# A change to a kernel

A Trainium2 kernel in raw Bass. Each change is traced through the code before it is run; then its result is given, and at the end why.

## The inputs

From the reference program:

~~~python
D_MODEL = 1024
BATCH = 1
SEQ = 1024
DEPTH = 1
GRID_W = 64
CTX_LEN = 256
D_MIX = D_MODEL
D_MLSTM = D_MIX // 2
D_CONV = D_MIX - D_MLSTM
M_HEADS = 4
V_DIM = D_MLSTM // M_HEADS
QK_DIM = V_DIM // 2
D_QK = M_HEADS * QK_DIM
N_GATES = 4 * M_HEADS
CHUNK = 128
CONV_WIDTH = 31
N_EXPERTS = 64
TOP_K = 8
D_EXPERT = D_MODEL // 4
D_SHARED = D_EXPERT
ROUTE_SCALE = 2.5
EXPERT_BLOCK = 128
EPS = 1e-6
IN_SPLITS = (D_QK, 2 * D_QK, 2 * D_QK + D_MLSTM, 2 * D_QK + 2 * D_MLSTM,
             2 * D_QK + 2 * D_MLSTM + N_GATES, 2 * D_QK + 2 * D_MLSTM + N_GATES + D_CONV)
D_IN = 2 * D_QK + 2 * D_MLSTM + N_GATES + 2 * D_CONV
CHUNK_2 = 64
LEFT_CHUNKS = 8
BAND = LEFT_CHUNKS + 1
ATTN_HEADS = 8
HEAD_DIM = 64
D_ATTN = ATTN_HEADS * HEAD_DIM
MAX_REL = 256
REL_FUTURE = CHUNK_2 - 1
N_REL = REL_FUTURE + MAX_REL + 1
D_SSM = D_MODEL // 2
SSM_GROUP = 16
SSM_GROUPS = D_SSM // SSM_GROUP
SSM_STATE = 64
STEP_MIN = 0.001
STEP_MAX = 0.1
N_BRANCH = 2
N_GROUPS = 4
TOP_K_2 = 2
def setup_inputs(seed=0):
    out = dict(first_inputs(seed))
    for name, value in second_inputs(seed + 1).items():
        if name != "x":
            out[name + "_2"] = value
    return out
def setup_inputs(seed=0):
    import zlib
    import numpy as np
    out = dict(_drawn_inputs(seed))
    spreads = {}
    factors = {'conv_ln_b': 2.819,
     'mix_norm_gain_2': 3.657,
     'b_gate_2': 8.0,
     'q_gain_2': 8.0,
     'k_gain_2': 5.985,
     'rel_bias_2': 5.44,
     'ssm_lambda_re_2': 64.0,
     'ssm_log_step_2': 18.887,
     'ssm_b_re_2': 31.728,
     'ssm_b_im_2': 24.624,
     'ssm_c_re_2': 28.848,
     'ssm_c_im_2': 24.952,
     'b_glu_2': 23.275,
     'group_bias_2': 46.705,
     'expert_bias_2': 33.413,
     'ssm_lambda_im_2': 6.289,
     'ffn_norm_gain_2': 4.721}
    for name, (base, spread) in spreads.items():
        noise = np.random.default_rng([zlib.crc32(name.encode()), seed]).standard_normal(out[name].shape)
        drawn = base * np.exp(spread * noise) if base else spread * noise
        out[name] = jnp.asarray(drawn.astype(out[name].dtype))
    for name, factor in factors.items():
        out[name] = (out[name] * factor).astype(out[name].dtype)
    return out
~~~

## The kernel

This version passes the check below. Parts that the changes do not touch are left out, as marked.

~~~python
import math
from contextlib import ExitStack
import concourse.bass as bass
from concourse import mybir
F32 = mybir.dt.float32
F32R = mybir.dt.float32r
I32 = mybir.dt.int32
ACT = mybir.ActivationFunctionType
ALU = mybir.AluOpType
AX_X = mybir.AxisListType.X
P = 128
D = 1024
KD = D // P
T = 1024
# ... lines 15 to 37 left out
        self.sem, self.n = nc.alloc_semaphore(name), 0
    def then(self, ins):
        self.n += 1
        return ins.then_inc(self.sem, 1)
# ... lines 42 to 51 left out
    sb = lambda name, shape, dt=F32: nc.alloc_sbuf_tensor(name, shape, dt)
    s.psum = nc.alloc_psum_tensor("psum", [P, 8 * 512], F32)
    s.bank = [s.psum[:, i * 512:(i + 1) * 512] for i in range(8)]
    s.ident = sb("ident", [P, P])
# ... lines 56 to 64 left out
    s.x_at = -(-nc.sbuf_base // 32) * 32
# ... lines 66 to 81 left out
def sem(s, name):
    s.sems.append(s.nc.alloc_semaphore(name))
    return s.sems[-1]
# ... lines 85 to 203 left out
        self.s, self.at, self.slots, self.part, self.gain_row = s, at, slots, part, gain_row
# ... lines 205 to 207 left out
    def load(self, pool):
        A, s = self.s.A, self.s
        src = A["w_ada"][0].rearrange("(h k p) n -> h p k n", p=P, h=2)
        for h in range(2):
            c0 = (2 + 3 * h) * D
            pool.dma_start(s.gpost[:, h, :], A["b_ada"][0:1, c0:c0 + D].to_broadcast([P, D])).then_inc(self.rows_in, 16)
        n_gain = 0
        for q in range(2 * self.TILES):
            j, kh = divmod(q, 2)
            if q >= 2:
                pool.wait_ge(self.ada_used, q - 1)
            c0 = 2 * D + j * 512
            pool.dma_start(self.slots[q % 2], src[kh][:, :, c0:c0 + 512]).then_inc(self.ada_in[q % 2], 16)
            if kh == 0 and (2 + j // 2) % 3 == 2:
                if n_gain:
                    pool.wait_ge(self.finished, n_gain if n_gain < 3 else self.TILES - 1)
                name = ("g_post_mix", "g_post_ffn")[n_gain // 2]
                pool.dma_start(self.gain_row[:, :], A[name][0:1, (j % 2) * 512:(j % 2) * 512 + 512].to_broadcast([P, 512])).then_inc(self.gain_in, 16)
                n_gain += 1
# ... lines 227 to 232 left out
        to = self.part[:, j % 2, :]
# ... lines 234 to 265 left out
def stage_norm(s, name, src, n_tiles, dst, gain, shift, loaded=None, rows_to=None, sums=None, keep=None):
# ... lines 267 to 273 left out
        normed, turned, moved_a, moved_v = (sem(s, f"{name}_{x}") for x in ("normed", "turned", "moved_a", "moved_v"))
# ... lines 275 to 342 left out
        turned, moved_a, moved_v, kept, src_kept, shift_set = (sem(s, f"{name}_{x}") for x in ("turned", "moved_a", "moved_v", "kept", "src_kept", "shift_set"))
# ... lines 344 to 427 left out
    for j, before in reversed(list(enumerate((8, 10, 12, 14, 16, 18, 42, 45)))):
# ... lines 429 to 436 left out
    for kind, _, _ in plan:
        count[kind in by_act] += 1
        place.append(count[kind in by_act])
# ... lines 440 to 442 left out
        w_in = A["w_in"][0].rearrange("(k p) n -> p k n", p=P)
# ... lines 444 to 460 left out
                def load(slot, c0, signal, to=0, n=512):
                    for k in range(0, KD, 4):
                        sp.dma_start(ring[:, slot, k:k + 4, to:to + n], w_in[:, k:k + 4, c0:c0 + n]).then_inc(signal, 16)
# ... lines 464 to 676 left out
    sb = lambda name, shape: s.mixer.enter_context(nc.sbuf_tensor(name, shape, F32))
# ... lines 678 to 694 left out
    s.E, s.EM, s.MX, s.EI, s.EN, s.WS, s.EA = (sb(n, [P, STEPS, 2, H1]) for n in ("E", "EM", "MX", "EI", "EN", "WS", "EA"))
    s.M = sb("M", [P, STEPS + 1, 2, H1])
    s.NMT = sb("NMT", [NCOL, P])
def stage_mlstm(s):
# ... lines 699 to 709 left out
    with nc.sbuf_tensor("neg_mask", [P, 2, P], F32) as neg_mask, \
# ... lines 711 to 720 left out
        with nc.Block() as block:
# ... lines 722 to 790 left out
            def _(act):
# ... lines 792 to 800 left out
                for u, (j, d, h) in enumerate(units):
# ... lines 802 to 804 left out
                    if v >= 0:
# ... lines 806 to 808 left out
                        act.activation(inter[:, v % 2, :], s.bank[2 + v % 2][:, 256:256 + W], ACT.Copy,
                                       scale=s.EI[:, j, d, h:h + 1]).then_inc(inter_ready, 1)
# ... lines 811 to 865 left out
def stage_mix(s):
    nc, A = s.nc, s.A
    N = 512
    with nc.sbuf_tensor("sqh", [P, NT, D_V], F32) as sqh, nc.sbuf_tensor("norm_g", [P, D_V], F32) as norm_g, \
# ... lines 870 to 872 left out
        h_ready, turned, moved_v, moved_a = (sem(s, f"x_{x}") for x in ("h_ready", "turned", "moved_v", "moved_a"))
        mean_done, centred, squared, var_done, y_inv, y_root, y_ready = (sem(s, f"x_{x}") for x in ("mean_done", "centred", "squared", "var_done", "y_inv", "y_root", "y_ready"))
# ... lines 875 to 959 left out
class Post:
    def __init__(self, s, name, y, post, stack, loaded=None, x_back=None):
# ... lines 962 to 964 left out
        self.ss = stack.enter_context(s.nc.sbuf_tensor(f"{name}_pss", [P, NT], F32))
        self.summed, self.inverted, self.rooted, self.scaled, self.x_summed = (
            sem(s, f"{name}_p_{x}") for x in ("summed", "inverted", "rooted", "scaled", "x_summed"))
        self.added = [sem(s, f"{name}_p_added_{x}") for x in ("v", "p")]
    def scalar(self, act, t):
        one = self.ss[:, t:t + 1]
# ... lines 971 to 986 left out
    def vector(self, dve, t):
        one = self.ss[:, t:t + 1]
# ... lines 989 to 999 left out
def stage_out(s, name, src_T, src_low, w_src, post, x_src=None, bias_src=None, src_high=None):
    nc = s.nc
    with ExitStack() as stack:
        sb = lambda n, shape: stack.enter_context(nc.sbuf_tensor(f"{name}_{n}", shape, F32))
        with nc.sbuf_tensor(f"{name}_w_low", [P, KD, D], F32) as w_low:
            pass
        w, w_high = sb("w", [P, KD, D]), sb("w_high", [P, KD, D])
# ... lines 1007 to 1012 left out
        w_in = [sem(s, f"{name}_w_in{i}") for i in range(KD // 2)]
# ... lines 1014 to 1017 left out
        R = lambda ap: ap.bitcast(F32R)
# ... lines 1019 to 1022 left out
        with nc.Block() as block:
            @block.sync
            def _(sp):
                src = w_src.rearrange("(k p) n -> p k n", p=P)
# ... lines 1027 to 1076 left out
            def _(dve):
                for k in range(0, KD, 2):
                    src_part(dve, k)
                    dve.wait_ge(w_cut, k // 2 + 1)
                    dve.tensor_tensor(R(w_low[:, k:k + 2, :]), w[:, k:k + 2, :], w_high[:, k:k + 2, :], ALU.subtract).then_inc(w_ready, 1)
# ... lines 1082 to 1085 left out
                for i in range(2 * NT):
                    t, n = divmod(i, 2)
                    dve.wait_ge(done, i + 1)
                    if inline and n == 0 and t >= SLOTS:
                        dve.wait_ge(inline.added[t % 2], (t - SLOTS) // 2 + 1)
                    cols = slice(n * 512, (n + 1) * 512)
                    other = b[:, cols] if bias_src is not None else s.x[:, t, cols]
                    to = y[:, t % SLOTS, cols] if post is not None else s.x[:, t, cols]
# ... lines 1094 to 1098 left out
class Moe:
    def __init__(self, s, name, E, K, F):
        self.name, self.E, self.K, self.F = name, E, K, F
        self.NB = T * K // P + E
        nc = s.nc
# ... lines 1104 to 1129 stand in the diff
    with nc.sbuf_tensor("w_router", [P, KD, E], F32) as w, nc.sbuf_tensor("b_router", [P, E], F32) as b, \
            nc.sbuf_tensor("score", [P, NT, E], F32) as score, nc.sbuf_tensor("biased", [P, NT, E], F32) as biased, \
            nc.sbuf_tensor("rest", [P, NT, E], F32) as rest, nc.sbuf_tensor("top", [P, NT, 8], F32) as top, \
            nc.sbuf_tensor("wsum", [P, NT], F32) as wsum:
        w_in, logits_done, scored = sem(s, "r_w_in"), sem(s, "r_logits_done"), sem(s, "r_scored")
        with nc.Block() as block:
            @block.sync
            def _(sp):
                sp.dma_start(w[:, :, :], A["w_router"][0].rearrange("(p k) e -> p k e", p=P)).then_inc(w_in, 16)
                sp.dma_start(b[:, :], A["b_router"][0:1, :].to_broadcast([P, E])).then_inc(w_in, 16)
                shared.load(sp)
            @block.tensor
            def _(pe):
                pe.wait_ge(w_in, 32)
# ... lines 1144 to 1149 left out
            def _(act):
                act.wait_ge(logits_done, 1)
                act.activation(score[:, :, :], s.bank[0][:, :].rearrange("p (t e) -> p t e", e=E), ACT.Sigmoid).then_inc(scored, 1)
# ... lines 1153 to 1169 left out
def stage_dispatch(s, mo, gate, mask, start, idx_g, idx_s, row_w, side=None):
    nc = s.nc
    E, K, NB, name = mo.E, mo.K, mo.NB, mo.name
    with nc.sbuf_tensor(f"{name}_key", [P, NT, E], F32) as key, nc.sbuf_tensor(f"{name}_blocks", [P, E], F32) as blocks, \
            nc.sbuf_tensor(f"{name}_before", [P, NT + 1, E], F32) as before, nc.sbuf_tensor(f"{name}_ends", [P, E + 1], F32) as ends, \
            nc.sbuf_tensor(f"{name}_base", [P, E], F32) as base, nc.sbuf_tensor(f"{name}_keys", [P, NT, 8], F32) as keys, \
            nc.sbuf_tensor(f"{name}_dest", [P, NT, K], I32) as dest, nc.sbuf_tensor(f"{name}_pair", [P, NT, K, 3], F32) as pair, \
            nc.sbuf_tensor(f"{name}_hit", [P, E], F32) as hit, nc.sbuf_tensor(f"{name}_tok_i", [P, NT], I32) as tok_i, \
            nc.sbuf_tensor(f"{name}_empty_i", [P, P], I32) as empty_i, nc.sbuf_tensor(f"{name}_empty", [P, P, 3], F32) as empty, \
            nc.sbuf_tensor(f"{name}_back", [P, P, 3], F32) as back:
        ranks_done, keys_ready, empty_ready, table_set = (sem(s, f"{name}_{x}") for x in ("ranks_done", "keys_ready", "empty_ready", "table_set"))
        scattered, read_back, turned, iotas = (sem(s, f"{name}_{x}") for x in ("scattered", "read_back", "tab_turned", "iotas"))
        with nc.Block() as block:
            @block.gpsimd
# ... lines 1184 to 1190 stand in the diff
                    for k in range(K):
                        pool.indirect_dma_start(mo.table, bass.IndirectOffsetOnAxis(ap=dest[:, t, k:k + 1], axis=0),
                                                pair[:, t, k, :], None, bounds_check=NB * P - 1).then_inc(scattered, 16)
            @block.sync
            def _(sp):
                sp.wait_ge(empty_ready, 1)
                sp.dma_start(mo.table.rearrange("(b s) c -> b (s c)", s=P),
                             empty[0:NB, :, :].rearrange("b s c -> b (s c)")).then_inc(table_set, 16)
                for e in range(2):
                    mo.load(sp, e, e)
# ... lines 1201 to 1206 left out
            def _(pe):
                pe.matmul(s.bank[0][:, 0:NT * E], s.tri_le[:, :], mask[:, :, :].rearrange("p t e -> p (t e)"), start=True, stop=True)
                pe.matmul(s.bank[1][:, 0:NT * E], s.ones[:, :], mask[:, :, :].rearrange("p t e -> p (t e)"), start=True, stop=True).then_inc(ranks_done, 1)
# ... lines 1210 to 1212 left out
                for c in range(3):
                    last = pe.transpose(s.bank[2][:, c * P:c * P + NB], back[0:NB, :, c], s.ident[0:NB, 0:NB])
                last.then_inc(turned, 1)
            @block.scalar
            def _(act):
                if side:
                    side.scalar(act)
# ... lines 1220 to 1226 stand in the diff
                    for k in range(K):
                        c.then(dve.tensor_copy(pair[:, :, k, col], tok_i[:, :]))
                c.wait(dve)
                dve.tensor_copy(empty[:, :, 1], empty_i[:, :]).then_inc(empty_ready, 1)
                dve.wait_ge(ranks_done, 1)
                c.then(dve.memset(ends[:, 0:1], 0.0))
                c.then(dve.memset(blocks[:, :], 1.0))
                c.then(dve.memset(before[:, 0, :], 0.0))
                c.link(dve, dve.tensor_copy(before[:, 1:NT + 1, :], s.bank[1][:, 0:NT * E].rearrange("p (t e) -> p t e", t=NT)))
                for t in range(2, NT + 1):
                    c.link(dve, dve.tensor_tensor(before[:, t, :], before[:, t, :], before[:, t - 1, :], ALU.add))
# ... lines 1238 to 1246 left out
                for t in range(NT):
# ... lines 1248 to 1252 left out
                    dve.sem_inc(keys_ready, 1)
                    if side and t in side.AFTER:
                        side.multiply(dve, side.AFTER.index(t))
                if side:
                    side.vector(dve)
# ... lines 1258 to 1266 stand in the diff
    E, F, NB, name = mo.E, mo.F, mo.NB, mo.name
    KF = F // P
    R = lambda ap: ap.bitcast(F32R)
    with ExitStack() as stack:
# ... lines 1271 to 1296 stand in the diff
            with eng.Fori(0, E // 4 - 1) as ep:
                end = None
                for b in range(4):
                    end = one(4 * ep + b, b, ep, False, end)
            end = None
            for b in range(4):
                end = one(E - 4 + b, b, E // 4 - 1, b == 3, end)
# ... lines 1304 to 1315 stand in the diff
                    pool.tensor_copy(ig_now[:, :], idx_g[:, bass.ds(g, 1)]).then_inc(ig_set, 1)
                    pool.wait_ge(ig_set, g + 1)
# ... lines 1318 to 1464 stand in the diff
                        cut(e + 1, (b + 1) % 4)
                    lo = first_block(dve, e) if lo is None else lo
                    hi = first_block(dve, e + 1)
# ... lines 1468 to 1478 stand in the diff
    def __init__(self, s, mo, buffers):
        tensor = lambda n, shape: buffers.enter_context(s.nc.sbuf_tensor(n, shape, F32))
        self.s, self.mo = s, mo
        self.ws, self.wsd = tensor("ws", [P, 2, KD, F1]), tensor("wsd", [P, self.KF, D])
        self.silu, self.hid, self.y = tensor("sh_silu", [P, 2, 512]), tensor("sh_hid", [P, self.KF, T]), tensor("sh_y", [P, self.Y, D])
        self.w_in, self.gu_done, self.silu_ready, self.hid_ready, self.down_done, self.moved = (
            sem(s, f"sh_{x}") for x in ("w_in", "gu_done", "silu_ready", "hid_ready", "down_done", "moved"))
        self.stored = [sem(s, f"sh_stored{i}") for i in range(self.Y)]
    def load(self, sp):
        A = self.s.A
        for i, n in enumerate(("ws_gate", "ws_up")):
            src = A[n][0].rearrange("(p k) f -> p k f", p=P)
            sp.dma_start(self.ws[:, i, :, :], src).then_inc(self.w_in, 16)
        sp.dma_start(self.wsd[:, :, :], A["ws_down"][0].rearrange("(k p) d -> p k d", p=P)).then_inc(self.w_in, 16)
    def store(self, sp):
        for t in range(NT):
            sp.wait_ge(self.moved, 2 * (t + 1))
            sp.dma_start(self.mo.acc[t * P:(t + 1) * P, :], self.y[:, t % self.Y, :]).then_inc(self.stored[t % self.Y], 16)
        for slot in range(self.Y):
            sp.wait_ge(self.stored[slot], 16 * NT // self.Y)
    def tensor(self, pe):
        s, KF = self.s, self.KF
        pe.wait_ge(self.w_in, 48)
# ... lines 1502 to 1510 left out
        for i in range(2 * NT):
# ... lines 1512 to 1519 left out
            last.then_inc(self.down_done, 1)
    def scalar(self, act):
        for i in range(2 * self.KF):
            act.wait_ge(self.gu_done, 2 * i + 1)
# ... lines 1524 to 1526 left out
    def multiply(self, dve, i):
        n, f = divmod(i, self.KF)
        dve.wait_ge(self.gu_done, 2 * i + 2)
# ... lines 1530 to 1532 left out
    def vector(self, dve):
        for i in range(2 * NT):
            t, n = divmod(i, 2)
            dve.wait_ge(self.down_done, i + 1)
# ... lines 1537 to 1539 left out
def ffn1(s):
    nc, A = s.nc, s.A
    mo = Moe(s, "moe1", E1, TOP1, F1)
    gain, shift = (lambda k: s.mod[:, 3, k, 0:1]), (lambda k: s.mod[:, 2, k, 0:1])
    x_kept = nc.dram_tensor("x1_kept", (T, D), F32, kind="Internal").ap()
    stage_norm_rows(s, "norm_f", s.hT, gain, shift, mo.rows, x_kept)
# ... lines 1546 to 1553 stand in the diff
            shared = Shared(s, mo, routing)
            stage_route1(s, mo, gate, mask, shared)
            stage_dispatch(s, mo, gate, mask, start, idx_g, idx_s, row_w, shared)
        stage_experts(s, mo, start, idx_g, idx_s, row_w)
    with ExitStack() as stack:
        acc = stack.enter_context(nc.sbuf_tensor("acc_tok", [P, NT, D], F32))
        acc_in = [sem(s, f"acc1_in{t}") for t in range(NT)]
        x_back = [sem(s, f"x1_back{t}") for t in range(NT)]
        post = Post(s, "post_f", acc, 1, stack, x_back=x_back)
        with nc.Block() as block:
            @block.sync
            def _(sp):
                for t in range(NT):
                    sp.dma_start(acc[:, t, :], mo.acc[t * P:(t + 1) * P, :]).then_inc(acc_in[t], 16)
# ... lines 1568 to 1590 left out
N_REL = FUTURE + MAX_REL + 1
REXT = P - 1 + KEYS
GRP, SG, SP_ = 32, 16, 64
GG = GRP // 2
# ... lines 1595 to 1600 left out
class RelativeBias:
    LO = P - 1 - FUTURE
    def __init__(self, s, stack):
        self.s = s
        self.ext = s.nc.dram_tensor("rel_ext", (H2, REXT + 1), F32, kind="Internal")
        self.tile = stack.enter_context(s.nc.sbuf_tensor("bias2", [P, H2, KEYS], F32))
        self.row = stack.enter_context(s.nc.sbuf_tensor("rext", [H2, REXT + 1], F32))
        self.rel_in, self.ext_ready, self.stored, self.loaded = (sem(s, f"b_{x}") for x in ("rel_in", "ext_ready", "stored", "loaded"))
    def load(self, sp):
        sp.dma_start(self.row[:, self.LO:self.LO + N_REL], self.s.A["rel_bias_2"][0]).then_inc(self.rel_in, 16)
    def spread(self, sp):
# ... lines 1612 to 1614 left out
        src = self.ext.ap()
# ... lines 1616 to 1618 left out
    def extend(self, dve):
        row, lo, hi = self.row, self.LO, self.LO + N_REL
# ... lines 1621 to 1627 left out
class SsmParameters:
    LRE, LIM, STEP, MAG, ANG, SH, CH, AR, AI, FR, FI, T0, T1, T2, M8, NR = range(16)
    def __init__(self, s, stack):
        self.s = s
        sb = lambda name, shape: stack.enter_context(s.nc.sbuf_tensor(name, shape, F32))
# ... lines 1633 to 1660 left out
    def load(self, sp):
        A = self.s.A
        sp.dma_start(self.lam[:, 0, :], A["ssm_lambda_re_2"][0].rearrange("(g two) p -> g (two p)", two=2)).then_inc(self.ins, 16)
        sp.dma_start(self.lam[:, 1, :], A["ssm_lambda_im_2"][0].rearrange("(g two) p -> g (two p)", two=2)).then_inc(self.ins, 16)
        sp.dma_start(self.step2[:, :], A["ssm_log_step_2"][0].rearrange("(g two) -> g two", two=2)).then_inc(self.ins, 16)
        for r, n in enumerate(("ssm_b_re_2", "ssm_b_im_2")):
            sp.dma_start(self.B[:, r, :, :], A[n][0].rearrange("(g two) p c -> (two p) g c", two=2)).then_inc(self.b_in, 16)
        for r, n in enumerate(("ssm_c_re_2", "ssm_c_im_2")):
            src = A[n][0].rearrange("(g two) c p -> g c two p", two=2)
            for g in range(GG):
                q = (g % 8) * SG
                sp.dma_start(self.X[q:q + SG, 2 * r + g // 8, :].rearrange("c (two p) -> c two p", two=2), src[g]).then_inc(self.c_in, 16)
# ... lines 1673 to 1714 left out
        for part in TWO_PI:
# ... lines 1716 to 1752 left out
        for _ in range(3):
# ... lines 1754 to 1760 left out
def stage_qkv(s, qT, kT, v_tok, q_tok, k_tok, bias, ssm):
# ... lines 1762 to 1764 left out
    with nc.sbuf_tensor("w2_ring", [P, 2, KD, 512], F32) as ring, nc.sbuf_tensor("qk_ss", [P, 2, NT * H2], F32) as ss:
        w_ready = [sem(s, f"a_w{i}") for i in range(3)]
        done, copied_v, copied_a, squared, inverted, rooted = (sem(s, f"a_{x}") for x in ("done", "copied_v", "copied_a", "squared", "inverted", "rooted"))
        normed, turned, moved_v, moved_a = (sem(s, f"a_{x}") for x in ("normed", "turned", "moved_v", "moved_a"))
# ... lines 1769 to 1870 left out
        scored, biased, maxed, exped, turned, moved, attended, taken = (sem(s, f"t_{x}") for x in ("scored", "biased", "maxed", "exped", "turned", "moved", "attended", "taken"))
# ... lines 1872 to 1966 left out
        sb = lambda name, shape: ctx.enter_context(nc.sbuf_tensor(name, shape, F32))
# ... lines 1968 to 1983 left out
        sb = lambda name, shape: ctx.enter_context(nc.sbuf_tensor(name, shape, F32))
# ... lines 1985 to 2072 left out
    V, WT, TM, EC, ES, MG, R, SP, dskip = (t[n] for n in ("V", "WT", "TM", "EC", "ES", "MG", "R", "SP", "dskip"))
# ... lines 2074 to 2082 left out
    loc_done, rotated, sp_ready, y_done, y_ready, gelu_ready = (sem(s, f"u_{x}") for x in ("loc_done", "rotated", "sp_ready", "y_done", "y_ready", "gelu_ready"))
# ... lines 2084 to 2208 left out
        sb = lambda name, shape: ctx.enter_context(nc.sbuf_tensor(name, shape, F32))
# ... lines 2210 to 2216 left out
        t["R"] = sb("ssm_R", [P, 2, GG, NCH])
        t["rot"] = sb("ssm_rot", [P, 512])
        stage_ssm(s, t, yT)
def stage_branches(s, yaT, ysT, mT):
    nc, A = s.nc, s.A
    with nc.sbuf_tensor("h_high", [P, KD, T], F32) as h_high, nc.sbuf_tensor("gw_high", [P, 2, KD, 2, P], F32) as w_high, \
            nc.sbuf_tensor("wb_ring", [P, 2, KD, P], F32) as wb, \
            nc.sbuf_tensor("branch_sig", [P, 2, 2, 512], F32) as sig, nc.sbuf_tensor("branch_tmp", [P, 2, 512], F32) as tmp:
        w, w_low = (x[:, 0:4, :].rearrange("p a n -> p (a n)").rearrange("p (q k b c) -> p q k b c", q=2, k=KD, b=2)
# ... lines 2226 to 2231 left out
        R = lambda ap: ap.bitcast(F32R)
        with nc.Block() as block:
# ... lines 2234 to 2243 left out
            def _(pe):
                for i in range(2 * KD):
# ... lines 2246 to 2258 left out
                    for b in range(2):
                        for k in range(KD):
                            if i == 0 and b == 0:
                                pe.wait_ge(h_low_ready, k + 1)
                            high, low = R(w_high[:, m % 2, k, b, :]), R(w_low[:, m % 2, k, b, :])
# ... lines 2264 to 2269 left out
            def _(act):
                def cut(m):
                    act.wait_ge(w_ready[m % 2], 48 * (m // 2 + 1))
                    if m >= 2:
                        act.wait_ge(merged, 2 * (m - 1))
                    act.activation(R(w_high[:, m % 2]), w[:, m % 2], ACT.Copy).then_inc(w_cut, 1)
# ... lines 2276 to 2310 left out
def stage_route2(s, mo, gate, mask):
    nc, A = s.nc, s.A
    NL = NG2 + E2
    with nc.sbuf_tensor("w_r2", [P, KD, NL], F32) as w, nc.sbuf_tensor("b_r2", [P, NL], F32) as b, \
# ... lines 2315 to 2319 left out
        w_in, logits_done, to_exp, exped = (sem(s, f"q_{x}") for x in ("w_in", "logits_done", "to_exp", "exped"))
        one = lambda x, n: x.rearrange("p (t o) -> p t o", o=1).to_broadcast([P, NT, n])
        with nc.Block() as block:
# ... lines 2323 to 2343 left out
            def _(dve):
# ... lines 2345 to 2375 left out
                dve.sem_inc(to_exp, 1)
# ... lines 2377 to 2382 left out
                L(dve.tensor_tensor(gate[:, :, :], gate[:, :, :], one(sums[:, 0, :], E2), ALU.mult))
def ffn2(s):
    nc, A = s.nc, s.A
    mo = Moe(s, "moe2", E2, TOP2, F2)
    v = VEC["ffn_norm_gain_2"]
    gain = lambda k: s.vec[:, v + k:v + k + 1]
    stage_norm_rows(s, "norm_g", s.hT, gain, None, mo.rows, mo.acc)
    out_stored = sem(s, "out_stored")
# ... lines 2391 to 2398 stand in the diff
            stage_dispatch(s, mo, gate, mask, start, idx_g, idx_s, row_w)
        stage_experts(s, mo, start, idx_g, idx_s, row_w)
    with nc.Block() as block:
        @block.sync
        def _(sp):
            sp.dma_start(s.out[0], mo.acc[0:T, :]).then_inc(out_stored, 16)
            sp.wait_ge(out_stored, 16)
def block2(s):
    nc, A = s.nc, s.A
    x_kept = nc.dram_tensor("x2_kept", (T, D), F32, kind="Internal").ap()
# ... lines 2409 to 2451 left out
~~~

## The check

Each version is built for the chip and then run in the instruction-level simulator with its race detector on. The run must end, and the outputs must be finite and agree with the reference within bounds. A version can fail by a data race, a semaphore race, a deadlock, NaN or inf, wrong values, a read of memory that it has not written, or a refusal by the build. The simulator fills memory that was never written with NaN and refuses most reads of bytes that still belong to an earlier tile. The race detector takes semaphore waits and drains, with what follows from them, as order. Queue order serves between TensorE's matmuls and transposes, except in the row-tile case below; on another engine it does not order a compute instruction's write after an earlier compute instruction's read, whatever the distance. It also counts as data races, when nothing orders them, two engines on one PSUM bank and 32-partition quadrant, reads included; two matmuls from different row tiles of one tiling mode into one bank and quadrant; and two Pool instructions in which different Q7 cores both read or both write the same 16 partitions, the cores being counted from each operand's start partition. A wait on an engine's compute instruction covers its earlier compute instructions. Most reads of SBUF or PSUM bytes last written under another tensor's name are refused, padding included.

## Change 1, to the kernel above

~~~diff
--- before.py
+++ after.py
@@ -1104,26 +1104,28 @@
         self.rows = nc.dram_tensor(f"{name}_rows", (T, D), F32, kind="Internal").ap()
         self.acc = nc.dram_tensor(f"{name}_acc", (T + P, D), F32, kind="Internal").ap()
         self.table = nc.dram_tensor(f"{name}_table", (self.NB * P, 3), F32, kind="Internal").ap()
-    N_LOAD, RAW, HIGH = 3, 4, 2
+    RAW, HIGH = 4, 2
     GATE, UP, DOWN = slice(0, 2048), slice(2048, 4096), slice(4096, 6144)
     def hold_weights(self, s, buffers, w_gate, w_up, w_down):
         self.buffers = buffers
-        self.raw, self.low = [], []
-        self.w_in = [sem(s, f"{self.name}_w_in{r}") for r in range(self.RAW)]
+        self.raw_at = -(-s.nc.sbuf_base // 32) * 32
+        self.raw = []
+        self.gu_in = [sem(s, f"{self.name}_gu_in{r}") for r in range(self.RAW)]
+        self.dn_in = [sem(s, f"{self.name}_dn_in{r}") for r in range(self.RAW)]
         self.sources = (w_gate, w_up, w_down)
         for r in range(2):
             self.add_slot(s, r)
     def add_slot(self, s, r):
-        with s.nc.sbuf_tensor(f"{self.name}_low{r}", [P, 6144], F32) as low:
-            pass
-        self.low.append(low)
         self.raw.append(self.buffers.enter_context(s.nc.sbuf_tensor(f"{self.name}_raw{r}", [P, 6144], F32)))
+    def load_gate_up(self, sp, e, r):
+        for part, src in zip((self.GATE, self.UP), self.sources):
+            sp.dma_start(self.raw[r][:, part], src[bass.ds(e, 1), :, :].rearrange("o (p k) f -> p (o k f)", p=P)).then_inc(self.gu_in[r], 16)
+    def load_down(self, sp, e, r):
+        sp.dma_start(self.raw[r][:, self.DOWN].rearrange("p (k d) -> p k d", d=D),
+                     self.sources[2][bass.ds(e, 1), :, :].rearrange("o (k p) d -> p (o k) d", p=P)).then_inc(self.dn_in[r], 16)
     def load(self, sp, e, r):
-        w_gate, w_up, w_down = self.sources
-        for part, src in ((self.GATE, w_gate), (self.UP, w_up)):
-            sp.dma_start(self.raw[r][:, part], src[bass.ds(e, 1), :, :].rearrange("o (p k) f -> p (o k f)", p=P)).then_inc(self.w_in[r], 16)
-        sp.dma_start(self.raw[r][:, self.DOWN].rearrange("p (k d) -> p k d", d=D),
-                     w_down[bass.ds(e, 1), :, :].rearrange("o (k p) d -> p (o k) d", p=P)).then_inc(self.w_in[r], 16)
+        self.load_gate_up(sp, e, r)
+        self.load_down(sp, e, r)
 def stage_route1(s, mo, gate, mask, shared):
     nc, A = s.nc, s.A
     E = mo.E
@@ -1184,7 +1186,8 @@
             def _(pool):
                 pool.iota(tok_i[:, :], pattern=[[P, NT]], base=0, channel_multiplier=1).then_inc(iotas, 1)
                 pool.iota(empty_i[:, :], pattern=[[1, P]], base=T, channel_multiplier=0).then_inc(iotas, 1)
-                pool.iota(idx_s[:, 0:1], pattern=[[0, 1]], base=T, channel_multiplier=1).then_inc(iotas, 1)
+                pool.iota(idx_s[:, 0:2], pattern=[[0, 2]], base=T, channel_multiplier=1).then_inc(iotas, 1)
+                pool.iota(idx_s[:, NB + 2:NB + 3], pattern=[[0, 1]], base=T, channel_multiplier=1).then_inc(iotas, 1)
                 pool.wait_ge(table_set, 16)
                 for t in range(NT):
                     pool.wait_ge(keys_ready, t + 1)
@@ -1220,7 +1223,7 @@
             @block.vector
             def _(dve):
                 c = s.dve_c
-                dve.wait_ge(iotas, 3)
+                dve.wait_ge(iotas, 4)
                 c.then(dve.memset(empty[:, :, 0], float(T)))
                 c.then(dve.memset(empty[:, :, 2], 0.0))
                 for col in range(2):
@@ -1258,9 +1261,9 @@
                 dve.wait_ge(turned, 1)
                 c.then(dve.memset(idx_g[:, NB:NB + 2], T))
                 c.then(dve.tensor_copy(idx_g[:, 0:NB], s.bank[2][:, 0:NB]))
-                c.then(dve.tensor_copy(idx_s[:, 1:NB + 1], s.bank[2][:, P:P + NB]))
-                c.then(dve.memset(row_w[:, 0:1], 0.0))
-                c.then(dve.tensor_copy(row_w[:, 1:NB + 1], s.bank[2][:, 2 * P:2 * P + NB]))
+                c.then(dve.tensor_copy(idx_s[:, 2:NB + 2], s.bank[2][:, P:P + NB]))
+                c.then(dve.memset(row_w[:, 0:2], 0.0))
+                c.then(dve.tensor_copy(row_w[:, 2:NB + 2], s.bank[2][:, 2 * P:2 * P + NB]))
                 c.wait(dve)
 def stage_experts(s, mo, start, idx_g, idx_s, row_w):
     nc = s.nc
@@ -1271,26 +1274,30 @@
         sb = lambda n, shape, dt=F32: stack.enter_context(nc.sbuf_tensor(f"{name}_{n}", shape, dt))
         for r in range(2, mo.RAW):
             mo.add_slot(s, r)
-        raw, low, w_in = mo.raw, mo.low, mo.w_in
-        high = [nc.alloc_sbuf_tensor_at(f"{name}_high{h}", [P, 6144], F32, offset=s.x_at + h * 6144 * 4) for h in range(mo.HIGH)]
-        xg, y_blk = sb("xg", [P, D]), sb("y_blk", [P, D])
+        raw, RAW = mo.raw, mo.RAW
+        low = nc.alloc_sbuf_tensor_at(f"{name}_low", [P, RAW * 6144], F32, offset=mo.raw_at)
+        high = nc.alloc_sbuf_tensor_at(f"{name}_high", [P, mo.HIGH * 4096], F32, offset=s.x_at)
+        high_down = nc.alloc_sbuf_tensor_at(f"{name}_high_down", [P, RAW * 2048], F32, offset=s.x_at + mo.HIGH * 4096 * 4)
+        xg = sb("xg", [P, D])
+        y_at = -(-nc.sbuf_base // 32) * 32
+        y_blk = [sb(f"y_blk{q}", [P, D]) for q in range(2)]
+        both_y_blk = nc.alloc_sbuf_tensor_at(f"{name}_both_y_blk", [P, 2 * D], F32, offset=y_at)
         xg_high, xg_low = sb("xg_high", [P, KD, P]), sb("xg_low", [P, KD, P])
         silu, hid = sb("silu", [P, F]), sb("hid", [P, F])
         hid_high, hid_low = sb("hid_high", [P, KF, P]), sb("hid_low", [P, KF, P])
-        ig_now, is_now = sb("ig_now", [P, 1], I32), sb("is_now", [P, 1], I32)
+        ig_now, is_now = sb("ig_now", [P, 1], I32), [sb(f"is_now{q}", [P, 1], I32) for q in range(2)]
         gathered, turned, xh_ready, xl_ready = (sem(s, f"{name}_{x}") for x in ("gathered", "turned", "xh_ready", "xl_ready"))
         gu_done, silu_ready, hid_ready, hid_turned = (sem(s, f"{name}_{x}") for x in ("gu_done", "silu_ready", "hid_ready", "hid_turned"))
-        hh_ready, hl_ready, down_done, y_ready, added = (sem(s, f"{name}_{x}") for x in ("hh_ready", "hl_ready", "down_done", "y_ready", "added"))
+        hh_ready, hl_ready, down_done, y_ready = (sem(s, f"{name}_{x}") for x in ("hh_ready", "hl_ready", "down_done", "y_ready"))
+        added = [sem(s, f"{name}_added{q}") for q in range(2)]
         w_high, w_low = sem(s, f"{name}_w_high"), sem(s, f"{name}_w_low")
-        ig_set, is_set, blank, y_zero, by_zero = (sem(s, f"{name}_{x}") for x in ("ig_set", "is_set", "blank", "y_zero", "by_zero"))
+        ig_set, is_set, blank, y_zero, banks_zero = (sem(s, f"{name}_{x}") for x in ("ig_set", "is_set", "blank", "y_zero", "banks_zero"))
         ig_seen, y_seen, w_seen = (sem(s, f"{name}_{x}") for x in ("ig_seen", "y_seen", "w_seen"))
         HEAD = 1
         bgu, bh, bx = s.bank[0], s.bank[2], s.bank[4:6]
         by = s.bank[6:8]
         both_y = s.psum[:, 6 * 512:8 * 512]
-        gate_up = lambda t, k: t[:, 0:4096].rearrange("p (u k f) -> p u k f", u=2, k=KD)[:, :, k, :]
-        down = lambda t, f, n: t[:, 4096 + f * D + n * 512:4096 + f * D + (n + 1) * 512]
-        PARTS = (mo.GATE, mo.UP, mo.DOWN)
+        of_k = lambda ap, k: ap.rearrange("p (u k f) -> p u k f", u=2, k=KD)[:, :, k, :]
         def first_block(eng, e):
             return eng.value_load(start[0:1, bass.ds(e, 1)], min_val=0, max_val=NB)
         def experts(eng, one):
@@ -1304,12 +1311,15 @@
         with nc.Block() as block:
             @block.sync
             def _(sp):
-                for e in range(2, mo.RAW):
+                for e in range(2, RAW):
                     mo.load(sp, e, e)
                 with sp.Fori(1, E // 4) as ep:
                     for b in range(4):
-                        sp.wait_ge(down_done, first_block(sp, 4 * ep + b - 3) + HEAD)
-                        mo.load(sp, 4 * ep + b, b)
+                        after = first_block(sp, 4 * ep + b - 3)
+                        sp.wait_ge(gu_done, after + HEAD)
+                        mo.load_gate_up(sp, 4 * ep + b, b)
+                        sp.wait_ge(down_done, after + 1 + HEAD)
+                        mo.load_down(sp, 4 * ep + b, b)
             @block.gpsimd
             def _(pool):
                 def gather(g):
@@ -1318,147 +1328,160 @@
                     pool.sem_inc(ig_seen, 1)
                     pool.indirect_dma_start(xg[:, :], None, mo.rows, bass.IndirectOffsetOnAxis(ap=ig_now[:, 0:1], axis=0),
                                             bounds_check=T - 1, oob_is_err=False).then_inc(gathered, 16)
-                def scatter(g):
-                    pool.wait_ge(added, 16 * (g + 1))
-                    pool.tensor_copy(is_now[:, :], idx_s[:, bass.ds(g, 1)]).then_inc(is_set, 1)
-                    pool.wait_ge(is_set, g + 1)
-                    pool.wait_ge(y_ready, g + 1)
+                def scatter(c, q, before, ready):
+                    pool.wait_ge(added[q], 16 * (before + 1 + q))
+                    pool.tensor_copy(is_now[q][:, :], idx_s[:, bass.ds(c, 1)]).then_inc(is_set, 1)
+                    pool.wait_ge(is_set, c + 1)
+                    pool.wait_ge(y_ready, ready)
                     pool.sem_inc(y_seen, 1)
-                    pool.indirect_dma_start(mo.acc, bass.IndirectOffsetOnAxis(ap=is_now[:, 0:1], axis=0), y_blk[:, :], None,
-                                            compute_op=ALU.add).then_inc(added, 16)
-                def one(g):
-                    scatter(g)
-                    pool.wait_ge(turned, 2 * (g + 2))
-                    pool.wait_ge(gathered, 16 * (g + 2))
-                    gather(g + 2)
-                def expert(e, b, ep, last, lo):
-                    lo = first_block(pool, e) if lo is None else lo
-                    hi = first_block(pool, e + 1)
-                    with pool.Fori(lo, hi) as g:
-                        one(g)
-                    return hi
+                    pool.indirect_dma_start(mo.acc, bass.IndirectOffsetOnAxis(ap=is_now[q][:, 0:1], axis=0), y_blk[q][:, :], None,
+                                            compute_op=ALU.add).then_inc(added[q], 16)
                 pool.memset(xg[:, :], 0.0).then_inc(blank, 1)
-                pool.memset(y_blk[:, :], 0.0).then_inc(y_zero, 1)
+                pool.memset(y_blk[0][:, :], 0.0).then_inc(y_zero, 1)
                 pool.wait_ge(blank, 1)
                 gather(0)
                 pool.wait_ge(y_zero, 1)
-                pool.dma_start(mo.acc[T:T + P, :], y_blk[:, :]).then_inc(added, 16)
+                pool.dma_start(mo.acc[T:T + P, :], y_blk[0][:, :]).then_inc(added[0], 16)
+                pool.sem_inc(added[1], 32)
                 pool.wait_ge(turned, 2)
                 pool.wait_ge(gathered, 16)
                 gather(1)
-                experts(pool, expert)
                 end = first_block(pool, E)
-                scatter(end)
-                pool.wait_ge(gathered, 16 * (end + 2))
-                pool.wait_ge(added, 16 * (end + 2))
+                pairs = end >> 1
+                with pool.Fori(0, pairs) as j:
+                    for q in range(2):
+                        g = 2 * j + q
+                        pool.wait_ge(turned, 2 * (g + 2))
+                        pool.wait_ge(gathered, 16 * (g + 2))
+                        gather(g + 2)
+                        scatter(g, q, j, g + 1)
+                scatter(2 * pairs, 0, pairs, 2 * pairs + 1)
+                scatter(2 * pairs + 1, 1, pairs, 2 * pairs + 2)
+                scatter(2 * pairs + 2, 0, pairs + 1, end + 2)
+                pool.wait_ge(gathered, 32 * (pairs + 1))
+                pool.wait_ge(added[0], 16 * (pairs + 3))
+                pool.wait_ge(added[1], 16 * (pairs + 3))
             @block.tensor
             def _(pe):
-                for counter in (gu_done, down_done):
+                slot_before = pe.alloc_register(f"{name}_slot_before")
+                for counter in (gu_done, down_done, hid_turned):
                     pe.sem_inc(counter, HEAD)
-                def turn(k):
-                    last = pe.transpose(bx[k // 4][:, (k % 4) * P:(k % 4 + 1) * P], xg[:, k * P:(k + 1) * P], s.ident[:, :])
-                    if k % 4 == 3:
-                        last.then_inc(turned, 1)
-                def one(g, r, h, e):
-                    w_hi, w_lo = high[h], low[r]
+                def turn():
+                    for k in range(KD):
+                        last = pe.transpose(bx[k // 4][:, (k % 4) * P:(k % 4 + 1) * P], xg[:, k * P:(k + 1) * P], s.ident[:, :])
+                        if k % 4 == 3:
+                            last.then_inc(turned, 1)
+                def down(g, r):
+                    pe.wait_ge(y_ready, g + 1)
+                    pe.wait_ge(hh_ready, g + 1)
+                    pe.wait_ge(hl_ready, g + 1)
+                    for f in range(KF):
+                        for n in range(2):
+                            w_hi = R(high_down[:, bass.ds(r * 2048 + (f * D + n * 512), 512)])
+                            w_lo = R(low[:, bass.ds(r * 6144 + (4096 + f * D + n * 512), 512)])
+                            pe.matmul(by[n][:, :], R(hid_high[:, f, :]), w_hi, start=(f == 0), stop=False)
+                            pe.matmul(by[n][:, :], R(hid_high[:, f, :]), w_lo, start=False, stop=False)
+                            last = pe.matmul(by[n][:, :], R(hid_low[:, f, :]), w_hi, start=False, stop=(f == KF - 1))
+                    last.then_inc(down_done, 1)
+                def one(g, b):
+                    w_hi, w_lo = high[:, (b % 2) * 4096:(b % 2 + 1) * 4096], low[:, b * 6144:b * 6144 + 4096]
+                    r = pe.snap(slot_before, min_val=0, max_val=RAW - 1)
                     pe.wait_ge(xh_ready, 2 * (g + 1))
                     pe.wait_ge(xl_ready, 2 * (g + 1))
                     to = bgu.rearrange("p (u f) -> p u f", u=2)
                     for k in range(KD):
                         x_hi, x_lo = R(xg_high[:, k, :]), R(xg_low[:, k, :])
-                        pe.matmul(to, x_hi, R(gate_up(w_hi, k)), start=(k == 0), stop=False)
-                        pe.matmul(to, x_hi, R(gate_up(w_lo, k)), start=False, stop=False)
-                        last = pe.matmul(to, x_lo, R(gate_up(w_hi, k)), start=False, stop=(k == KD - 1))
+                        pe.matmul(to, x_hi, R(of_k(w_hi, k)), start=(k == 0), stop=False)
+                        pe.matmul(to, x_hi, R(of_k(w_lo, k)), start=False, stop=False)
+                        last = pe.matmul(to, x_lo, R(of_k(w_hi, k)), start=False, stop=(k == KD - 1))
                     last.then_inc(gu_done, 1)
                     pe.wait_ge(gathered, 16 * (g + 2))
-                    for k in range(6):
-                        turn(k)
+                    turn()
+                    down(g, r)
                     pe.wait_ge(hid_ready, g + 1)
                     for f in range(KF):
                         last = pe.transpose(bh[:, f * P:(f + 1) * P], hid[:, f * P:(f + 1) * P], s.ident[:, :])
                     last.then_inc(hid_turned, 1)
-                    for k in range(6, KD):
-                        turn(k)
-                    pe.wait_ge(y_ready, g + 1)
-                    pe.wait_ge(w_low, 3 * e + 3)
-                    pe.wait_ge(hh_ready, g + 1)
-                    for f in range(KF):
-                        for n in range(2):
-                            pe.matmul(by[n][:, :], R(hid_high[:, f, :]), R(down(w_hi, f, n)), start=(f == 0), stop=False)
-                            pe.matmul(by[n][:, :], R(hid_high[:, f, :]), R(down(w_lo, f, n)), start=False, stop=False)
-                    pe.wait_ge(hl_ready, g + 1)
-                    for f in range(KF):
-                        for n in range(2):
-                            last = pe.matmul(by[n][:, :], R(hid_low[:, f, :]), R(down(w_hi, f, n)), start=False, stop=(f == KF - 1))
-                    last.then_inc(down_done, 1)
+                    pe.reg_mov(slot_before, b)
                 def expert(e, b, ep, last, lo):
                     lo = first_block(pe, e) if lo is None else lo
                     hi = first_block(pe, e + 1)
-                    pe.wait_ge(w_low, 3 * e + 2)
+                    pe.wait_ge(w_low, 3 * e + 3)
                     pe.sem_inc(w_seen, 1)
                     with pe.Fori(lo, hi) as g:
-                        one(g, b, b % mo.HIGH, e)
+                        one(g, b)
                     return hi
+                pe.reg_mov(slot_before, 0)
                 pe.wait_ge(gathered, 16)
-                for k in range(KD):
-                    turn(k)
+                turn()
                 experts(pe, expert)
+                down(first_block(pe, E), (E - 1) % RAW)
             @block.scalar
             def _(act):
-                def cut(e, r, ep, parts):
-                    act.wait_ge(w_in[r], 16 * mo.N_LOAD * (ep + 1))
-                    for part in parts:
-                        act.activation(R(high[r % mo.HIGH][:, part]), raw[r][:, part], ACT.Copy).then_inc(w_high, 1)
+                def cut(e, r, ep):
+                    act.wait_ge(mo.gu_in[r], 32 * (ep + 1))
+                    for part in (mo.GATE, mo.UP):
+                        at = (r % 2) * 4096 + part.start
+                        act.activation(R(high[:, at:at + 2048]), raw[r][:, part], ACT.Copy).then_inc(w_high, 1)
+                    act.wait_ge(mo.dn_in[r], 16 * (ep + 1))
+                    act.activation(R(high_down[:, r * 2048:(r + 1) * 2048]), raw[r][:, mo.DOWN], ACT.Copy).then_inc(w_high, 1)
                 def take(g, i):
                     act.wait_ge(turned, 2 * g + i + 1)
                     act.activation(R(xg_high[:, 4 * i:4 * i + 4, :]), bx[i].rearrange("p (k n) -> p k n", k=4), ACT.Copy).then_inc(xh_ready, 1)
                 def weigh(g):
                     act.wait_ge(down_done, g + HEAD)
-                    act.wait_ge(added, 16 * (g + 1))
-                    act.activation(y_blk[:, :], both_y, ACT.Copy, scale=row_w[:, bass.ds(g, 1)]).then_inc(y_ready, 1)
+                    act.wait_ge(added[0], 16 * ((g >> 1) + 1))
+                    act.wait_ge(added[1], 16 * (((g + 1) >> 1) + 1))
+                    act.activation(both_y_blk[:, bass.ds((g & 1) * D, D)], both_y, ACT.Copy, scale=row_w[:, bass.ds(g, 1)]).then_inc(y_ready, 1)
+                def take_hidden(g):
+                    act.wait_ge(hid_turned, g + HEAD)
+                    act.activation(R(hid_high[:, :, :]), bh[:, 0:F].rearrange("p (k n) -> p k n", k=KF), ACT.Copy).then_inc(hh_ready, 1)
                 def one(g):
                     weigh(g)
+                    take_hidden(g)
                     act.wait_ge(gu_done, g + 1 + HEAD)
                     act.activation(silu[:, :], bgu[:, 0:F], ACT.Silu).then_inc(silu_ready, 1)
                     take(g + 1, 0)
-                    act.wait_ge(hid_turned, g + 1)
-                    act.activation(R(hid_high[:, :, :]), bh[:, 0:F].rearrange("p (k n) -> p k n", k=KF), ACT.Copy).then_inc(hh_ready, 1)
                     take(g + 1, 1)
                 def expert(e, b, ep, last, lo):
-                    r, er = (b + 1) % 4, ep + (b == 3)
                     if not last:
-                        cut(e + 1, r, er, PARTS[0:2])
+                        cut(e + 1, (b + 1) % 4, ep + (b == 3))
                     lo = first_block(act, e) if lo is None else lo
-                    if not last:
-                        act.wait_ge(down_done, lo + HEAD)
-                        cut(e + 1, r, er, PARTS[2:3])
                     hi = first_block(act, e + 1)
                     with act.Fori(lo, hi) as g:
                         one(g)
                     return hi
                 s.act_c.link(act, act.activation(silu[:, 0:P], s.ident[:, :], ACT.Silu))
-                cut(0, 0, 0, PARTS)
+                cut(0, 0, 0)
                 take(0, 0)
                 take(0, 1)
-                act.wait_ge(by_zero, 1)
+                act.wait_ge(banks_zero, 2)
+                act.wait_ge(y_zero, 1)
                 experts(act, expert)
-                weigh(first_block(act, E))
+                end = first_block(act, E)
+                weigh(end)
+                take_hidden(end)
+                weigh(end + 1)
             @block.vector
             def _(dve):
                 def cut(e, r):
-                    for i, part in enumerate(PARTS):
+                    for i, part in enumerate((mo.GATE, mo.UP, mo.DOWN)):
+                        at = r * 6144 + part.start
+                        hi = high_down[:, r * 2048:(r + 1) * 2048] if i == 2 else high[:, (r % 2) * 4096 + part.start:(r % 2) * 4096 + part.stop]
                         dve.wait_ge(w_high, 3 * e + i + 1)
-                        dve.tensor_tensor(R(low[r][:, part]), raw[r][:, part], high[r % mo.HIGH][:, part], ALU.subtract).then_inc(w_low, 1)
+                        dve.tensor_tensor(R(low[:, at:at + 2048]), raw[r][:, part], hi, ALU.subtract).then_inc(w_low, 1)
                 def take(g, i):
                     dve.wait_ge(xh_ready, 2 * g + i + 1)
                     k = slice(4 * i, 4 * i + 4)
                     dve.tensor_tensor(R(xg_low[:, k, :]), bx[i].rearrange("p (k n) -> p k n", k=4), xg_high[:, k, :], ALU.subtract).then_inc(xl_ready, 1)
+                def take_hidden(g):
+                    dve.wait_ge(hh_ready, g + 1)
+                    dve.tensor_tensor(R(hid_low[:, :, :]), bh[:, 0:F].rearrange("p (k n) -> p k n", k=KF), hid_high[:, :, :], ALU.subtract).then_inc(hl_ready, 1)
                 def one(g):
+                    take_hidden(g)
                     dve.wait_ge(silu_ready, g + 1)
                     dve.tensor_tensor(hid[:, :], bgu[:, F:2 * F], silu[:, :], ALU.mult).then_inc(hid_ready, 1)
                     take(g + 1, 0)
-                    dve.wait_ge(hh_ready, g + 1)
-                    dve.tensor_tensor(R(hid_low[:, :, :]), bh[:, 0:F].rearrange("p (k n) -> p k n", k=KF), hid_high[:, :, :], ALU.subtract).then_inc(hl_ready, 1)
                     take(g + 1, 1)
                 def expert(e, b, ep, last, lo):
                     if not last:
@@ -1468,11 +1491,13 @@
                     with dve.Fori(lo, hi) as g:
                         one(g)
                     return hi
-                dve.memset(both_y, 0.0).then_inc(by_zero, 1)
+                dve.memset(both_y, 0.0).then_inc(banks_zero, 1)
+                dve.memset(bh, 0.0).then_inc(banks_zero, 1)
                 cut(0, 0)
                 take(0, 0)
                 take(0, 1)
                 experts(dve, expert)
+                take_hidden(first_block(dve, E))
 class Shared:
     KF, Y = F1 // P, 4
     AFTER = (2, 4, 5, 6)
@@ -1546,8 +1571,8 @@
     with ExitStack() as tables:
         tab = lambda name, shape, dt: tables.enter_context(nc.sbuf_tensor(name, shape, dt))
         start = tab("start1", [P, mo.E + 1], I32)
-        idx_g, idx_s = tab("idx_g1", [P, mo.NB + 2], I32), tab("idx_s1", [P, mo.NB + 1], I32)
-        row_w = tab("row_w1", [P, mo.NB + 1], F32)
+        idx_g, idx_s = tab("idx_g1", [P, mo.NB + 2], I32), tab("idx_s1", [P, mo.NB + 3], I32)
+        row_w = tab("row_w1", [P, mo.NB + 2], F32)
         mo.hold_weights(s, tables, A["we_gate"][0], A["we_up"][0], A["we_down"][0])
         with ExitStack() as routing:
             gate, mask = (routing.enter_context(nc.sbuf_tensor(n, [P, NT, mo.E], F32)) for n in ("gate1", "mask1"))
@@ -2391,8 +2416,8 @@
     with ExitStack() as tables:
         tab = lambda name, shape, dt: tables.enter_context(nc.sbuf_tensor(name, shape, dt))
         start = tab("start2", [P, mo.E + 1], I32)
-        idx_g, idx_s = tab("idx_g2", [P, mo.NB + 2], I32), tab("idx_s2", [P, mo.NB + 1], I32)
-        row_w = tab("row_w2", [P, mo.NB + 1], F32)
+        idx_g, idx_s = tab("idx_g2", [P, mo.NB + 2], I32), tab("idx_s2", [P, mo.NB + 3], I32)
+        row_w = tab("row_w2", [P, mo.NB + 2], F32)
         mo.hold_weights(s, tables, A["w_e_gate_2"][0], A["w_e_up_2"][0], A["w_e_down_2"][0])
         with nc.sbuf_tensor("gate2", [P, NT, mo.E], F32) as gate, nc.sbuf_tensor("mask2", [P, NT, mo.E], F32) as mask:
             stage_route2(s, mo, gate, mask)
~~~

### Trace

1. Hunks in order.
- `Moe`: the aliases `low{r}` and `w_in` go; new `raw_at`, `gu_in[r]`, `dn_in[r]`; the load splits into gate/up and down.
- Dispatch, Pool: `idx_s[:, 0:2]` and `idx_s[:, NB+2]` filled by two iotas; `iotas` reaches 4.
- Dispatch, DVE: waits `iotas >= 4`; `idx_s` and `row_w` shift by one column.
- Experts, buffers: one `low` over all four raw slots, `high` (2×4096), `high_down` (4×2048) at `s.x_at`, two `y_blk` with the alias `both_y_blk`, `is_now[q]`, `added[q]`, `banks_zero`.
- SP: gate/up load behind `gu_done`, down load behind `down_done`.
- Pool: loop over pairs of blocks, three tail scatters.
- PE: `down` lags one block, slot in register `slot_before`, `hid_turned` starts at HEAD.
- ACT and DVE: `cut` rewritten, `take_hidden` moved to the head of a block, `bh` zeroed, tails added.
- `ffn1`, `ffn2`: `idx_s` NB+3 wide, `row_w` NB+2 wide.

2. Dispatch. `iotas` has four increments and one wait on 4. With `end <= NB`, the last scatter column is `2*pairs+2 <= NB+2`, the last of NB+3 columns, written by the new iota. `weigh(end + 1)` reads `row_w` column at most NB+1, written by the copy. The two `idx_s` iotas write the same partitions from the same Q7 cores, at different columns.

3. Placement. `high` and `high_down` take 32 KiB + 32 KiB from `s.x_at`, against 48 KiB before. What lies in the further 16 KiB stands in lines left out. `low` assumes `raw0..raw3` are contiguous from `raw_at`; slots 2 and 3 come after the routing stack closes, and they had to be 24576 bytes each on the stack after slot 1, which fits.

4. The dummy `down(0, 0)`. It waits `y_ready`, `hh_ready`, `hl_ready >= 1`. ACT `take_hidden(0)` waits `hid_turned >= 1`, met by the HEAD increment, and reads `bh`, zeroed behind `banks_zero >= 2`. `high_down` slot 0 and `low` slot 0 are written under those names by `cut(0)`, covered by `pe.wait_ge(w_low, 3)`. The product is zero and finite.

5. Names of `y_blk`, first trips. Pool does `memset(y_blk[0])` and DMAs it to `mo.acc[T:T + P]`, `added[0]` = 16; `added[1]` = 32. ACT `weigh(0)` waits `added[0] >= 16`, then writes
`act.activation(both_y_blk[:, bass.ds((g & 1) * D, D)], both_y, ...)`
so bytes `y_at .. y_at+4096` are now last written under `both_y_blk`. Pool trip j=0, q=0 gathers block 2, then `scatter(0, 0, 0, 1)` waits `added[0] >= 16`, `y_ready >= 1` and issues
`indirect_dma_start(mo.acc, ..., y_blk[q][:, :], None, compute_op=ALU.add)`.
Who last wrote those bytes under `y_blk0`? Only the memset, which `weigh(0)` overwrote under the other name, and the wait on `y_ready` puts the read after that overwrite on every schedule. The check refuses most reads of bytes last written under another tensor's name. `y_blk[1]` is never written under its own name at all; `scatter(1, 1, 0, 2)` meets the same refusal. The old aliasing of `low` and `raw` always read bytes under the name that last wrote them: DMA writes `raw`, DVE reads `raw` and writes `low`, PE reads `low`. This read differs, and it fails at the first scatter of `ffn1`.

6. Is that scatter reached? It needs `turned >= 4`, `gathered >= 32`. PE: `turn()` gives 2; in `one(0)` it waits `xh_ready`, `xl_ready >= 2` (initial takes), runs gate/up, waits `gathered >= 32` (`gather(1)` needs only `turned >= 2`), turns to 4. ACT reaches `weigh(0)` after `cut(1)`, whose loads come from dispatch. No cycle stands in front.

7. Races ahead of that point.
- `bh`: DVE memset, ACT read behind `banks_zero`, DVE read behind `hh_ready`. The PE transpose into `bh` follows `down`'s waits on both readers.
- `hid_high`, `hid_low`: rewritten at g+1 behind `hid_turned >= g+2`, which follows `down(g)` on PE.
- `bgu`: gate/up g+1 waits `xh_ready >= 2g+4`, after silu on ACT; `hid_ready` was waited in block g.
- `xg`: `gather(2)` waits `turned >= 4`.
- `y_blk[0]`: the ACT write follows the DMA read through `added[0]`.
- `by`: `weigh(0)` reads before `down(0)` through `y_ready >= 1`.
None opens before the read in step 5.

8. Later `mo.acc` ordering. Scatter c waits only `added[q]`: c=2 waits `added[0] >= 32`, that is scatter 0. Scatter 1 is covered another way: `weigh(2)` waits `added[1] >= 16*((3>>1)+1)` = 32, already met by the preset. So scatter 2 is not ordered after scatter 1. At c=3, q=1, j=1 the wait is `added[1] >= 48` (scatter 1), and `weigh(3)` waits `added[0] >= 32` (scatter 0), not scatter 2. Adjacent scatters may be in flight together. Scatters 0 and 1 both add into rows T..T+127, and blocks of neighbouring experts can share tokens. The Trainium skill, "DMA: Bandwidth & Descriptors", states that an accumulating DMA beside another write of the same bytes loses additions unless the earlier one's semaphore is waited. This is a data race, first at scatter 1 against scatter 0, one scatter after step 5.

9. Weight slots. `cut(e+1)` writes `high[(e+1)%2]`, last read by gate/up of expert e-1; ACT's silu of that expert's last block waited on `gu_done`. `high_down` slot (e+1)%4 was last read for expert e-3, long covered. SP's down load waits `down_done >= after+2`, the lagged `down` of expert e-4's last block, and so it closes.

10. Tail counts. Gathers total `2 + 2*pairs`, matching `32*(pairs+1)`. `added[0]` totals 16·(1+pairs+2), `added[1]` 32+16·(pairs+1); both equal 16·(pairs+3). For odd `end`, `2*pairs+2 = end+1` and the last `y_ready` is `end+2`, matching. PE's last trip waits `gathered >= 16*(end+1)`, met for either parity.

11. Build. Matmul operands at register offsets and `pe.snap(..., min_val, max_val)` are new; the Trainium skill does not say the build refuses them, and no verdict rests on that.

12. Weighing. The read of `y_blk0` after a write under `both_y_blk` is certain on every schedule and comes at scatter 0. The unordered accumulates on `mo.acc` come one scatter later. The forecast is a refused read of bytes holding another tensor's data.

Verdict before the run: it reads memory that it has not written, or goes out of bounds (chance of passing: 5 in 100).

### Result

The version read memory that it had not written, or went out of bounds.

~~~text
RuntimeError: Attempt to read data for sbuf tensor moe1_y_blk0 (id: 133) accessed memory that's potentially conflicting with
  - moe1_both_y_blk_6414 (line 1284, 
~~~

## Trying a fix

Step 5 found this: at scatter 0 `moe1_y_blk0` (id 133) is read after `weigh(0)` wrote its bytes as `moe1_both_y_blk`, made at line 1284. Both scatter slots must read the alias. Step 8's unordered additions to `mo.acc` are closed too, by waiting on the other slot.

~~~diff
--- before.py
+++ after.py
@@ -1334,6 +1334,7 @@
                     pool.wait_ge(is_set, c + 1)
                     pool.wait_ge(y_ready, ready)
+                    pool.wait_ge(added[1 - q], 16 * (before + 2))
                     pool.sem_inc(y_seen, 1)
-                    pool.indirect_dma_start(mo.acc, bass.IndirectOffsetOnAxis(ap=is_now[q][:, 0:1], axis=0), y_blk[q][:, :], None,
+                    pool.indirect_dma_start(mo.acc, bass.IndirectOffsetOnAxis(ap=is_now[q][:, 0:1], axis=0), both_y_blk[:, q * D:(q + 1) * D], None,
                                             compute_op=ALU.add).then_inc(added[q], 16)
                 pool.memset(xg[:, :], 0.0).then_inc(blank, 1)
~~~

Each scatter now reads the half of `both_y_blk` that `weigh` wrote. Before scatter 2j the other semaphore holds 32 + 16j, before scatter 2j+1 it holds 16 + 16(j+1); both equal 16(before+2), so each scatter waits for the preceding one, tails included. No later `weigh` is needed for that, so no cycle arises. The remaining risk is a fault that the early stop hid, likely in placement at `s.x_at` or register operands on PE. Chance of passing: 72 in 100.

The patched version stopped with an error in the simulator.

~~~text
RuntimeError: Attempt to update semaphore #157 moe1_added1 in software dma but it must start at 0 and instead its value is 32
~~~

### A second try, on top of the first

The first fault is gone: scatter 0 now passes its read, and a fault it hid shows. The message says semaphore #157, `moe1_added1`, must be 0 when a software DMA first updates it, but holds 32. That is `pool.sem_inc(added[1], 32)`, set off by the change; the first DMA on it is scatter 1, from the Pool queue. `added[0]` and `gathered` begin with a DMA, so they are clean. All thresholds on `added[1]` count from 32, so this repair supplies 32 through DMA completions. Lowering the thresholds instead would give `weigh(0)` the value -16. Two repeats of the zero copy into the spare rows of `mo.acc` give 16 each, one awaited before the next. Since `weigh(0)` asks only for 16, ACT must first wait for 32, lest it overwrite `y_blk[0]` under the second copy.

~~~diff
--- before.py
+++ after.py
@@ -1344,5 +1344,8 @@
                 pool.wait_ge(y_zero, 1)
                 pool.dma_start(mo.acc[T:T + P, :], y_blk[0][:, :]).then_inc(added[0], 16)
-                pool.sem_inc(added[1], 32)
+                pool.wait_ge(added[0], 16)
+                for n in range(2):
+                    pool.dma_start(mo.acc[T:T + P, :], y_blk[0][:, :]).then_inc(added[1], 16)
+                    pool.wait_ge(added[1], 16 * (n + 1))
                 pool.wait_ge(turned, 2)
                 pool.wait_ge(gathered, 16)
@@ -1459,4 +1462,5 @@
                 act.wait_ge(banks_zero, 2)
                 act.wait_ge(y_zero, 1)
+                act.wait_ge(added[1], 32)
                 experts(act, expert)
                 end = first_block(act, E)
~~~

`added[1]` now starts at 0 with a DMA and reaches 32 in two ordered steps, so every later threshold and the final 16(pairs+3) stay valid. The copies write the same zero rows one after another, and ACT overwrites their source only after 32. Pool waits there only on its own DMAs, so no cycle arises. What remains is a fault later than scatter 0, in the lagged `down`, the tails or the placement. Chance of passing: 77 in 100.

The patched version passed the check.

The run confirms the renamed read and a DMA-started `added[1]`, in the simulator only, as no chip run was made. It does not prove the wait on the other slot, which no run tested alone. The patch cures the faults but gives up overlap between adjacent scatters; the head wait on `added[q]` is now redundant. The zero rows are copied three times. "All thresholds on `added[1]` count from 32" is false: `weigh(0)` asks for 16.

## Why change 1 failed

The first rule comes from the check and the message: most reads of bytes last written under another tensor's name are refused. Before the change one name, `y_blk`, served writer and scatter. On a chip the read is ordered by `y_ready` and would see the right bytes, since the alias lines up, so there only the checker objects.

The second fault rests on another rule. The Trainium skill, "DMA: Bandwidth & Descriptors", has a DMA semaphore at 0 when a DMA first uses it. The old single `added` obeyed this, because the zeroing copy was its first increment. The preset by `sem_inc` broke it.

The same page says that overlapping accumulates lose additions on trn2, so the adjacent unordered scatters of step 8 could give wrong sums on a chip. No run reported them. Before the change `pool.wait_ge(added, 16 * (g + 1))` covered the zeroing copy and all earlier scatters.

The trace in hindsight. Step 5 decided the first failure, by the right cause. One phrase of step 8 is false: "Scatter 1 is covered another way". The wait `added[1] >= 32` in `weigh(2)` is met by the preset 32, and covering scatter 1 takes 48; the step's conclusion of no order stands, though no run reported it.

Steps 5, 8 and 10 counted with the preset of 32 and did not ask whether a DMA semaphore may start there, so the second fault went unforeseen.

Step 3 rested on left-out lines for the further 16 KiB at `s.x_at` and on a guess that the four raw slots are contiguous. Step 11 left the register-offset operands open. The patched version keeps those lines and passed, which settles both for the build and the simulator only.

To carry over. When a change lays a second tensor name over existing buffers, list for each read the name that last wrote those bytes. When accumulating DMAs into one tensor are split over per-slot semaphores, check that each one is ordered after every earlier one that may touch the same bytes, and that each semaphore is still 0 when a DMA first increments it.
